# A change to a kernel

A Trainium2 kernel in raw Bass for eight cores. Each change is traced through the code before it is run; then its result is given, and at the end why.

## The inputs

From the reference program:

~~~python
D_MODEL = 1024
BATCH = 8
SEQ = 2048
DEPTH = 4
N_MIXERS = 2
N_A = (DEPTH + 1) // 2
N_B = DEPTH // 2
CONV_WIDTH = 31
POOL_WINDOWS = (2, 4, 8, 16)
N_POOL_GROUPS = len(POOL_WINDOWS)
POOL_GROUP = D_MODEL // N_POOL_GROUPS
D_FF = int(math.ceil(8 * D_MODEL / 3 / 256) * 256)
DN_ALPHA = float((2 * DEPTH) ** 0.25)
DN_BETA = float((8 * DEPTH) ** -0.25)
LN_EPS = 1e-5
kernel_name = "hybrid_conformer_conv_multiscale_pool_deepnorm"
def setup_inputs(seed: int = 0) -> dict:
    key = jax.random.key(seed)
    ks = jax.random.split(key, 24)
    f32 = jnp.float32
    D, C = D_MODEL, POOL_GROUP
    nrm = lambda k, shape, s: (jax.random.normal(k, shape, f32) * s).astype(f32)
    return {
        "x": nrm(ks[0], (BATCH, SEQ, D), 1.0),
        "a_w_in": nrm(ks[1], (N_A, D, 2 * D), D ** -0.5),
        "a_b_in": nrm(ks[2], (N_A, 2 * D), 0.01),
        "a_w_dw": nrm(ks[3], (N_A, CONV_WIDTH, 1, D), CONV_WIDTH ** -0.5),
        "a_b_dw": nrm(ks[4], (N_A, D), 0.01),
        "a_ln_g": 1.0 + nrm(ks[5], (N_A, D), 0.01),
        "a_ln_b": nrm(ks[6], (N_A, D), 0.01),
        "a_w_out": nrm(ks[7], (N_A, D, D), DN_BETA * D ** -0.5),
        "a_b_out": nrm(ks[8], (N_A, D), 0.01),
        "p_w": nrm(ks[9], (N_B, N_POOL_GROUPS, C, C), DN_BETA * C ** -0.5),
        "p_b": nrm(ks[10], (N_B, N_POOL_GROUPS, C), 0.01),
        "p_scale": 1.0 + nrm(ks[11], (N_B, D), 0.01),
        "ffn_w_gate": nrm(ks[12], (DEPTH, D, D_FF), D ** -0.5),
        "ffn_w_up": nrm(ks[13], (DEPTH, D, D_FF), D ** -0.5),
        "ffn_w_down": nrm(ks[14], (DEPTH, D_FF, D), DN_BETA * D_FF ** -0.5),
        "ln1_g": 1.0 + nrm(ks[15], (DEPTH, D), 0.01),
        "ln1_b": nrm(ks[16], (DEPTH, D), 0.01),
        "ln2_g": 1.0 + nrm(ks[17], (DEPTH, D), 0.01),
        "ln2_b": nrm(ks[18], (DEPTH, D), 0.01),
    }
~~~

## The kernel

This version passes the check below. Parts that the changes do not touch are left out, as marked.

~~~python
import contextlib
import numpy as np
import concourse.bass as bass
import concourse.mybir as mybir
from concourse.bass_utils import run_bass_kernel_spmd
F32 = mybir.dt.float32
BF16 = mybir.dt.bfloat16
AF = mybir.ActivationFunctionType
ALU = mybir.AluOpType
D = 1024
SEQ = 2048
NB = 8
DEPTH = 4
DFF = 2816
NJ = DFF // 128
HJ = NJ // 2
KW = 31
ALPHA = float((2 * DEPTH) ** 0.25)
EPS = 1e-5
POOL_W = (2, 4, 8, 16)
NS = 2 * DEPTH
NGU, NWD, NMR, NX8, NDD = 4, 3, 2, 3, 3
XG = 528
XR = 3 * XG + 524
C_ONE, C_PAR, C_MASK = 0, 128, 256
C_LN = C_MASK + 16
C_BO = C_LN + 128
C_BIN = C_BO + 16
C_CV = C_BIN + 32
C_PL = C_CV + 96
C_INV = C_PL + 32
NC = C_INV + 64
def is_conv(i):
    return (i // 2) % 2 == 0
def norm_slots(N, kind):
    out = [[("sum", N), ("mean", N), ("var", N), ("rstd", N), ("sub", N, 0), ("sub", N, 1)],
           [("sub", N, 2), ("sub", N, 3), ("mlt", N, 0), ("mlt", N, 1)],
           [(kind, N, 0), (kind, N, 1), ("mlt", N, 2), ("mlt", N, 3), ("sub", N, 4), ("sub", N, 5)],
           [(kind, N, 2), (kind, N, 3), ("sub", N, 6), ("sub", N, 7), ("mlt", N, 4), ("mlt", N, 5)],
           [("mlt", N, 6), ("mlt", N, 7)] + [(kind, N, c) for c in range(4, 8)]]
    return out
def ip(i, c):
    at = 3 if i == 1 else 1
    first = {0: [("w8", i, 0)] if i != 1 else [], at: [("xl", i, 0, 0), ("xl", i, 0, 1)], at + 1: [("xl", i, 1, 0)]}
    return [("ipg", i, c), ("ipv", i, c), ("glu", i, c)] + first.get(c, [])
def cv(i, c):
    nxt = [("w8", i, c + 1)] if c < 7 else [("w8", 1, 0)] if i == 0 else []
    nxt += [("xl", i, c + 1, 1)] * (c < 7) + [("xl", i, c + 2, 0)] * (c < 6)
    return [("cv", i, c)] + nxt + [("sqr", ("cl", i), c), ("acc", ("cl", i), c)]
def out_proj(i, d):
    N = ("n1", i)
    return [("out", i, d), ("sqr", N, d)] + ([("acc", N, d - 1)] if d else []) + ([("acc", N, 7)] if d == 7 else [])
def put(slots, first, parts):
    for q, part in enumerate(parts):
        slots[first + q] += part
def stage_slots(s):
    slots = []
    for h in range(2):
        slots += [[("gu", s, h * HJ + j)] for j in range(HJ)]
        if h == 1 and s == NS - 1:
            break
        for d in range(8):
            slots.append([("dn", s, h, d)])
            if h == 1:
                slots[-1] += [("sqr", ("n2", s), d)] + ([("acc", ("n2", s), d - 1)] if d else [])
    if s < NS - 1:
        slots[-1].append(("acc", ("n2", s), 7))
    i = s + 1
    if s:
        N = ("n2", s - 1)
        if s < NS - 1 and is_conv(i):
            put(slots, 0, norm_slots(N, "fin"))
            put(slots, 5, [[("fx", N, c) for c in range(4)], [("fx", N, c) for c in range(4, 8)]])
        else:
            put(slots, 0, norm_slots(N, "fx"))
    if s == NS - 1:
        return slots
    if s == 0:
        put(slots, 0, [cv(1, 0)[-2:] + cv(1, 1)[-2:] + cv(1, 2)] + [cv(1, c) for c in range(3, 8)])
        put(slots, 1, [[("xp", 1, 2 * q), ("xp", 1, 2 * q + 1)] for q in range(4)])
        put(slots, 7, norm_slots(("cl", 1), "fin"))
        first = 13
    elif is_conv(i):
        put(slots, 5, [ip(i, c) for c in range(8)])
        put(slots, 8, [cv(i, c) for c in range(8)])
        put(slots, 16, norm_slots(("cl", i), "fin"))
        first = 21
    else:
        parts = [("ph", i)] * (i % 2 == 0) + [("pl", i, g, part) for g in range(4) for part in range(g + 2)]
        put(slots, 5, [parts[2 * q:2 * q + 2] for q in range(8)])
        put(slots, 9, [[("pm", i, d)] for d in range(8)])
        put(slots, 13, [[("sqr", ("n1", i), d), ("acc", ("n1", i), d)] for d in range(8)])
        first = None
    if first is not None:
        put(slots, first, [out_proj(i, 2 * q) + out_proj(i, 2 * q + 1) for q in range(4)])
        put(slots, first + 4, norm_slots(("n1", i), "fin"))
    else:
        put(slots, 21, norm_slots(("n1", i), "fin"))
    return slots
def start_steps():
    out = [("cast", 0, c) for c in range(8)]
    for c in range(8):
        out += ip(0, c) + (cv(0, c - 2) if c > 1 else []) + [("xp", 0, c)]
        if 1 <= c <= 4:
            out += [("ldx", 2 * c - 2), ("ldx", 2 * c - 1)]
        if c >= 4:
            out += [("cast", 1, 2 * c - 8), ("cast", 1, 2 * c - 7)]
    out += ip(1, 0) + cv(0, 6) + ip(1, 1) + cv(0, 7)
    def some(kind, N, cs):
        return [(kind, N, c) for c in cs]
    def done(N, cs):
        return [x for c in cs for x in (("mlt", N, c), ("fin", N, c))]
    N = ("cl", 0)
    out += ip(1, 2)[:1] + [("sum", N), ("mean", N), ("var", N), ("rstd", N)] + some("sub", N, range(4)) + ip(1, 2)[1:]
    out += done(N, range(3)) + some("sub", N, (4,)) + ip(1, 3) + done(N, (3, 4)) + some("sub", N, (5, 6)) + ip(1, 4)
    out += done(N, (5, 6)) + some("sub", N, (7,)) + done(N, (7,)) + ip(1, 5)
    for d in range(8):
        out += out_proj(0, d)
    N = ("n1", 0)
    out += ip(1, 6)[:1] + [("sum", N), ("mean", N), ("var", N), ("rstd", N)] + some("sub", N, range(2)) + ip(1, 6)[1:]
    out += some("sub", N, (2,)) + done(N, range(2)) + some("sub", N, (3,)) + ip(1, 7) + cv(1, 0)[:-2]
    out += done(N, (2, 3)) + some("sub", N, range(4, 6)) + cv(1, 1)[:-2] + some("sub", N, (6, 7))
    out += some("mlt", N, range(4, 8)) + some("fin", N, range(4, 8))
    return out
def end_steps():
    out = []
    parts = [[] for _ in range(8)]
    for n in range(2):
        N = ("n2", NS - 1, n)
        for q in range(4):
            out += [("dq", n, q)]
            for d in (2 * q, 2 * q + 1):
                out += [("sqr", N, d)] + ([("acc", N, d - 1)] if d else [])
            out += ([("acc", N, 7)] if q == 3 else []) + parts[q]
        parts = norm_slots(N, "fx")
        parts = [parts[0], parts[1], parts[2], parts[3] + parts[4]]
    return out + [x for part in parts for x in part]
ORDER = start_steps() + [x for s in range(NS) for slot in stage_slots(s) for x in slot] + end_steps()
UNIT = {}
for _s in ORDER:
    if _s[0] == "gu":
        _names = [("gate",) + _s[1:], ("up",) + _s[1:]]
    elif _s[0] == "sum":
        _names = [("sumS", _s[1]), ("sumQ", _s[1])]
    elif _s[0] in ("dn", "dq", "ipg", "ipv", "cv", "out", "pm"):
        _names = [_s]
    else:
        _names = []
    for _n in _names:
        UNIT[_n] = len(UNIT)
def incs(step):
    kind = step[0]
    if kind in ("cast", "glu", "w8", "sub"):
        return {"v_" + kind: 1}
    if kind == "sqr":
        return {"a_sq": 1}
    if kind == "acc":
        return {"v_s": 1, "v_q": 1} if step[2] else {}
    if kind == "var":
        return {"v_t": 1}
    if kind == "rstd":
        return {"a_ln": 1, "a_rs": 1}
    if kind == "mlt":
        return {"v_mul": 1}
    if kind == "fin":
        return {"a_st": 1} if step[1][0] == "cl" else {"a_xb": 1}
    if kind in ("fx", "xp"):
        return {"a_x": 1}
    if kind == "ph":
        return {"v_pl": 1}
    if kind == "pl":
        g, part = step[2], step[3]
        if part == 0:
            return {"v_pl": 5}
        return {"v_pl": 4 if part == g + 1 and step[1] % 2 == 0 else 1}
    if kind == "pm":
        return {"v_pz": 1}
    return {}
AT = {}
_run = {}
for _s in ORDER:
    for _n, _i in incs(_s).items():
        _run[_n] = _run.get(_n, 0) + _i
        AT[_n, _s] = _run[_n]
MR = {}
MR_END = {}
X8I = {}
X8_CV = {}
DDI = {}
DDV = {}
for _s in ORDER:
    if _s[0] == "ipg" and _s[1] > 1 or _s[0] == "out" and _s[2] % 2 == 0 or _s[0] == "pm" and _s[2] == 0:
        MR_END[len(MR)] = {"ipg": ("ipv",) + _s[1:], "out": ("out", _s[1], _s[2] + 1), "pm": ("pm", _s[1], 7)}[_s[0]]
        MR[_s] = len(MR)
    if _s[0] == "xl":
        X8_CV[len(X8I)] = ("cv", _s[1], _s[2])
# ... lines 197 to 201 left out
GLUS = [_s for _s in ORDER if _s[0] == "glu"]
W8S = [_s for _s in ORDER if _s[0] == "w8"]
PMS = [_s for _s in ORDER if _s[0] == "pm"]
CLS = [_s[1] for _s in ORDER if _s[0] == "sum" and _s[1][0] == "cl"]
def pair(N):
    return N[1] % 2
def norm_row(N):
    return 2 * (N[1] // 2) + (0 if N[0] == "n1" else 1)
def out_of(i):
    return ("out", i, 7) if is_conv(i) else ("pm", i, 7)
def build():
    nc = bass.Bass("TRN2", target_bir_lowering=False, dynamic_dma_scratch_size=8192)
    CL, PL = (0, 2), (1, 3)
    def dram(name, shape, kind="ExternalInput"):
        return nc.dram_tensor(name, list(shape), F32, kind=kind).ap()
# ... lines 217 to 225 left out
    ud = nc.dram_tensor("ud", [2, 2, 8, 2, 16, 8, XG], BF16, kind="Internal")
    es = contextlib.ExitStack()
    with es:
        def sb(name, shape, dt=F32):
            return es.enter_context(nc.sbuf_tensor("sb_" + name, list(shape), dt))
        def sem(name):
            return es.enter_context(nc.semaphore("s_" + name))
        x = [sb(f"x{p}", [128, 8, 1024]) for p in range(2)]
        xb = [sb(f"xb{p}", [128, 8, 1024], BF16) for p in range(2)]
        h = sb("h", [128, HJ, 1024], BF16)
        gu = sb("gu", [128, NGU, 2048], BF16)
        wd = sb("wd", [128, NWD, HJ * 128], BF16)
        mr = sb("mr", [128, NMR, 2048], BF16)
# ... lines 239 to 251 left out
        hb = sb("hb", [128, 2, 8])
        sbp = sb("sbp", [128, 2, 8])
        ps = es.enter_context(nc.psum_tensor("ps", [128, 8, 512], F32))
        ones = cst[:, C_ONE:C_ONE + 128]
        par = cst[:, C_PAR:C_PAR + 128]
        mask = cst[:, C_MASK:C_MASK + 16]
        lnc = cst[:, C_LN:C_LN + 128].rearrange("p (n a c) -> p n a c", n=8, a=2)
        bo = cst[:, C_BO:C_BO + 16].rearrange("p (l c) -> p l c", l=2)
        bin_ = cst[:, C_BIN:C_BIN + 32].rearrange("p (l a c) -> p l a c", l=2, a=2)
        cvc = cst[:, C_CV:C_CV + 96].rearrange("p (l a c) -> p l a c", l=2, a=3)
        plc = cst[:, C_PL:C_PL + 32].rearrange("p (l a c) -> p l a c", l=2, a=2)
        inv = cst[:, C_INV:C_INV + 64].rearrange("p (g h c) -> p g h c", g=4, h=2)
        zz = sg[:].bitcast(BF16)[:, 0:256]
        w8f = w8[:].bitcast(F32).rearrange("p a b c -> p (a b c)")
        xh = w8f[:, 0:128].rearrange("p (c h n) -> p c h n", c=8, h=2)
        fx8 = w8f[:, 128:160].rearrange("p (c h n) -> p c h n", c=2, h=2)
        st = co[:].bitcast(BF16).rearrange("p a b -> p (a b)").rearrange("p (c n) -> p c n", c=8)
        xbf = [xb[p][:].bitcast(F32).rearrange("p a b -> p (a b)") for p in range(2)]
        ta = x8[:].bitcast(F32).rearrange("p a b c -> p (a b c)")[:, 0:2080].rearrange("p (c h n) -> p c h n", c=2, h=2)
        tb = [xbf[p][:, 0:2080].rearrange("p (c h n) -> p c h n", c=2, h=2) for p in range(2)]
        d_c, d_tab, d_z = sem("d_c"), sem("d_tab"), sem("d_z")
        d_x = [[sem(f"d_x{p}{c}") for c in range(8)] for p in range(2)]
        d_win = [sem(f"d_win{c}") for c in range(8)]
        d_gu = [sem(f"d_gu{n}") for n in range(NGU)]
        d_wd = [sem(f"d_wd{n}") for n in range(NWD)]
        d_mr = [sem(f"d_mr{n}") for n in range(NMR)]
        d_wt = [sem(f"d_wt{d}") for d in range(8)]
        d_dd = [sem(f"d_dd{n}") for n in range(NDD)]
        d_x8 = [sem(f"d_x8{n}") for n in range(NX8)]
        d_y = sem("d_y")
        full = [sem(f"full{n}") for n in range(4)]
        free = [sem(f"free{n}") for n in range(4)]
        v_z, v_k, v_cast, v_glu, v_w8, v_s, v_q, v_t, v_sub, v_mul, v_pl, v_pz = (
            sem(n) for n in ("v_z", "v_k", "v_cast", "v_glu", "v_w8", "v_s", "v_q", "v_t", "v_sub", "v_mul", "v_pl", "v_pz"))
        a_sq, a_ln, a_rs, a_st, a_xb, a_x = (sem(n) for n in ("a_sq", "a_ln", "a_rs", "a_st", "a_xb", "a_x"))
        NK = 4
        def bank(unit, n):
            return ps[:, 2 * (UNIT[unit] % 4) + n, :]
        def both(unit):
            b = 2 * (UNIT[unit] % 4)
            return ps[:, b:b + 2, :].rearrange("p a n -> p (a n)")
        def filled(unit):
            return full[UNIT[unit] % 4], UNIT[unit] // 4 + 1
        def emptied(unit):
            return free[UNIT[unit] % 4], UNIT[unit] // 4 + 1
        wdf = wd[:].rearrange("p a n -> p (a n)")
        def win_home(i, c):
            if i > 1:
                return mr[:, MR["ipg", i, c] % NMR, :]
            return mr[:, c, :] if c < 2 else gu[:, c - 2, :] if c < 6 else wdf[:, (c - 6) * 2048:(c - 5) * 2048]
        def ud_rows(i, c):
            return (((i // 4) * 2 + i % 2) * 8 + c) * 2 * 128 * XG
        def tail_home(d):
            if d < 3:
                return wd[:, (16 * NS - 8 + d) % NWD, :]
            if d < 7:
                return gu[:, (NJ * NS - 7 + d) % NGU, 0:HJ * 128]
            return mr[:, 0, 0:HJ * 128]
        def cols(N, t):
            return t[:, N[2] * 512:(N[2] + 1) * 512] if len(N) > 2 else t
        def norm_tile(N, c):
            p = pair(N)
            if N[0] != "cl":
                return cols(N, x[p][:, c, :])
            return co[:, c, :] if c < 4 else xbf[p][:, (c - 4) * 1024:(c - 3) * 1024]
        def norm_bufs(N):
            f = xbf[pair(N)]
            if N[0] == "cl":
                return [cs_sq[:]], cs_s[:], cs_q[:]
            return ([cols(N, f[:, 0:1024]), cols(N, f[:, 1024:2048])], cols(N, f[:, 2048:3072]),
                    cols(N, f[:, 3072:4096]))
        def stat(N, t):
            return t[:, 0:512] if N[0] == "cl" else t
        def sum_bank(N, name):
            u = (name, N)
            return bank(u, 0) if N[0] == "cl" or len(N) > 2 else both(u)
        block = es.enter_context(nc.Block())
        @block.tensor
        def _(e):
            def product(unit, lhs, rhs, n_k):
                for k in range(n_k):
                    for n in range(2):
                        ins = e.matmul(bank(unit, n), lhs(k), rhs(k, n), start=(k == 0), stop=(k == n_k - 1))
                return ins
            for step in ORDER:
                kind = step[0]
                if kind == "gu":
                    s, j = step[1], step[2]
                    p = s % 2
                    J = NJ * s + j
                    e.wait_ge(d_gu[J % NGU], 16 * (J // NGU + 1))
                    if j == 0:
                        for k in range(8):
                            e.wait_ge(a_xb, AT["a_xb", ("fin", ("n1", s), k)])
                    for half, name in enumerate(("gate", "up")):
                        u = (name, s, j)
                        e.wait_ge(free[UNIT[u] % 4], UNIT[u] // 4)
                        product(u, lambda k: gu[:, J % NGU, half * 1024 + k * 128:half * 1024 + (k + 1) * 128],
                                lambda k, n: xb[p][:, k, n * 512:(n + 1) * 512], 8).then_inc(full[UNIT[u] % 4], 1)
                elif kind == "dn":
                    s, hh, d = step[1:]
                    n_w = 16 * s + 8 * hh + d
                    e.wait_ge(d_wd[n_w % NWD], 16 * (n_w // NWD + 1))
                    e.wait_ge(free[UNIT[step] % 4], UNIT[step] // 4)
                    for k in range(HJ):
                        if d == 0:
                            e.wait_ge(*emptied(("up", s, hh * HJ + k)))
                        for n in range(2):
                            ins = e.matmul(bank(step, n), wd[:, n_w % NWD, k * 128:(k + 1) * 128],
                                           h[:, k, n * 512:(n + 1) * 512], start=(k == 0), stop=(k == HJ - 1))
                    ins.then_inc(full[UNIT[step] % 4], 1)
                elif kind == "dq":
                    n, q = step[1], step[2]
                    e.wait_ge(free[UNIT[step] % 4], UNIT[step] // 4)
                    for d in (2 * q, 2 * q + 1):
                        if n == 0:
                            e.wait_ge(d_wt[d], 16)
                        for k in range(HJ):
                            if n == 0 and d == 0:
                                e.wait_ge(*emptied(("up", NS - 1, HJ + k)))
                            ins = e.matmul(bank(step, d % 2), tail_home(d)[:, k * 128:(k + 1) * 128],
                                           h[:, k, n * 512:(n + 1) * 512], start=(k == 0), stop=(k == HJ - 1))
                    ins.then_inc(full[UNIT[step] % 4], 1)
                elif kind in ("ipg", "ipv"):
                    i, c = step[1], step[2]
# ... lines 377 to 384 left out
                    if UNIT[step] >= 4:
                        e.wait_ge(free[UNIT[step] % 4], UNIT[step] // 4)
                    for k in range(8):
                        if kind == "ipg" and c == 0 and i < 2:
                            e.wait_ge(v_cast, AT["v_cast", ("cast", i, k)])
                        elif kind == "ipg" and c == 0:
                            e.wait_ge(a_xb, AT["a_xb", ("fin", ("n2", i - 2), k)])
                        for n in range(2):
                            ins = e.matmul(bank(step, n), wi[:, off + k * 128:off + (k + 1) * 128],
                                           xb[p][:, k, n * 512:(n + 1) * 512], start=(k == 0), stop=(k == 7))
                    ins.then_inc(full[UNIT[step] % 4], 1)
                elif kind == "cv":
                    i, c = step[1], step[2]
                    e.wait_ge(v_w8, AT["v_w8", ("w8", i, c)])
                    e.wait_ge(free[UNIT[step] % 4], UNIT[step] // 4)
                    for r in range(2):
                        u = X8I[i, c, r]
                        e.wait_ge(d_x8[u % NX8], 16 * (u // NX8 + 1))
                        for m in range(4):
                            for g in range(4):
                                ins = e.matmul(bank(step, r)[g * 32:(g + 1) * 32, :],
                                               w8[:, (r * 4 + g) * 4 + m, :, :].rearrange("p a b -> p (a b)"),
                                               x8[:, u % NX8, g, 12 - 4 * m:12 - 4 * m + 512],
                                               start=(m == 0), stop=(m == 3))
                    ins.then_inc(full[UNIT[step] % 4], 1)
                elif kind == "sum":
                    N = step[1]
                    _, s_, q_ = norm_bufs(N)
                    for name, src, done in (("sumS", s_, v_s), ("sumQ", q_, v_q)):
                        u = (name, N)
                        e.wait_ge(done, AT["v_s" if name == "sumS" else "v_q", ("acc", N, 7)])
                        e.wait_ge(free[UNIT[u] % 4], UNIT[u] // 4)
                        for n in range(1 if len(N) > 2 else 2):
                            if N[0] == "cl":
                                ins = e.matmul(bank(u, 0), par, src[:, n * 512:(n + 1) * 512], start=(n == 0), stop=(n == 1))
                            else:
                                ins = e.matmul(bank(u, n), ones, src[:, n * 512:(n + 1) * 512], start=True, stop=True)
                        ins.then_inc(full[UNIT[u] % 4], 1)
                elif kind == "out":
                    i, d = step[1], step[2]
                    m = MR["out", i, d - d % 2]
                    e.wait_ge(d_mr[m % NMR], 16 * (m // NMR + 1))
                    e.wait_ge(free[UNIT[step] % 4], UNIT[step] // 4)
                    for k in range(8):
                        if d == 0 and k % 2 == 0:
                            for c in (k, k + 1):
                                q = DDI["fin", ("cl", i), c]
                                e.wait_ge(d_dd[q % NDD], DDV[q])
                        for n in range(2):
                            ins = e.matmul(bank(step, n), mr[:, m % NMR, (d % 2) * 1024 + k * 128:(d % 2) * 1024 + (k + 1) * 128],
                                           st[:, k, n * 512:(n + 1) * 512], start=(k == 0), stop=(k == 7))
                    ins.then_inc(full[UNIT[step] % 4], 1)
                elif kind == "pm":
                    i, d = step[1], step[2]
# ... lines 439 to 441 left out
                    e.wait_ge(v_pl, AT["v_pl", ("pl", i, g, g + 1)])
                    e.wait_ge(free[UNIT[step] % 4], UNIT[step] // 4)
                    product(step, lambda k: mr[:, m % NMR, (g * 2 + k) * 256 + (d % 2) * 128:(g * 2 + k) * 256 + (d % 2) * 128 + 128],
                            lambda k, n: st[:, 2 * g + k, n * 512:(n + 1) * 512], 2).then_inc(full[UNIT[step] % 4], 1)
        @block.scalar
        def _(e):
# ... lines 448 to 450 left out
            for step in ORDER:
                kind = step[0]
                if kind == "gu":
                    s, j = step[1], step[2]
                    u = ("gate", s, j)
                    e.wait_ge(*filled(u))
                    if prev_up is not None:
                        e.wait_ge(*emptied(prev_up))
                    else:
                        e.wait_ge(d_z, 32)
                    e.activation(out=sg[:], in_=both(u), func=AF.Silu).then_inc(free[UNIT[u] % 4], 1)
                    prev_up = ("up", s, j)
                elif kind == "ipg":
                    i, c = step[1], step[2]
# ... lines 465 to 468 left out
                    e.activation(out=th[:], in_=both(step), func=AF.Tanh, bias=hb[:, i // 4, c:c + 1],
                                 scale=0.5).then_inc(free[UNIT[step] % 4], 1)
                elif kind == "ipv":
                    i, c = step[1], step[2]
# ... lines 473 to 475 left out
                    e.activation(out=vv[:], in_=both(step), func=AF.Identity, bias=bin_[:, i // 4, 0, c:c + 1],
                                 scale=1.0).then_inc(free[UNIT[step] % 4], 1)
                elif kind == "cv":
                    i, c = step[1], step[2]
# ... lines 480 to 484 left out
                    z = norm_tile(("cl", i), c)
                    b = cvc[:, i // 4, 0, 2 * c:2 * c + 2]
                    e.activation(out=z[:, 0:512], in_=bank(step, 0), func=AF.Identity, bias=b[:, 0:1], scale=1.0)
                    e.activation(out=z[:, 512:1024], in_=bank(step, 1), func=AF.Identity, bias=b[:, 1:2],
                                 scale=1.0).then_inc(free[UNIT[step] % 4], 1)
                elif kind == "sqr":
                    N, c = step[1], step[2]
                    sq, s_, q_ = norm_bufs(N)
                    if N[0] == "n2":
                        e.wait_ge(*emptied(("dq", N[2], c // 2) if len(N) > 2 else ("dn", N[1], 1, c)))
                        if c == 0:
                            e.wait_ge(*filled(("up", N[1], NJ - 1)))
                    elif N[0] == "cl":
                        e.wait_ge(*emptied(("cv", N[1], c)))
                        if c == 0 and N[1]:
                            e.wait_ge(v_mul, AT["v_mul", ("mlt", CLS[CLS.index(N) - 1], 7)])
                    elif is_conv(N[1]):
                        e.wait_ge(*emptied(("out", N[1], c)))
# ... lines 503 to 506 left out
                    if c > len(sq):
                        e.wait_ge(v_q, AT["v_q", ("acc", N, c - len(sq))])
                    e.activation(out=sq[(c - 1) % len(sq)] if c else q_, in_=norm_tile(N, c),
                                 func=AF.Square).then_inc(a_sq, 1)
                elif kind == "mean":
                    N = step[1]
                    u = ("sumS", N)
                    e.wait_ge(*filled(u))
                    e.activation(out=stat(N, norm_bufs(N)[1]), in_=sum_bank(N, "sumS"), func=AF.Copy).then_inc(free[UNIT[u] % 4], 1)
                elif kind == "rstd":
                    N = step[1]
                    q_ = stat(N, norm_bufs(N)[2])
                    e.wait_ge(*emptied(("sumQ", N)))
                    e.activation(out=q_, in_=q_, func=AF.Ln, bias=EPS, scale=1.0).then_inc(a_ln, 1)
                    e.wait_ge(a_ln, AT["a_ln", step])
                    e.activation(out=q_, in_=q_, func=AF.Exp, scale=-0.5).then_inc(a_rs, 1)
                elif kind == "fin" and step[1][0] == "cl":
                    N, c = step[1], step[2]
                    n = DDI[step]
                    z = norm_tile(N, c)
                    ln = cvc[:, N[1] // 4, 1:3, 2 * c:2 * c + 2]
                    e.wait_ge(v_mul, AT["v_mul", ("mlt", N, c)])
                    if n >= NDD:
                        e.wait_ge(d_dd[n % NDD], DDV[n - NDD])
                    e.activation(out=dd[:, n % NDD, 0:512], in_=z[:, 0:512], func=AF.Silu, bias=ln[:, 1, 0:1], scale=ln[:, 0, 0:1])
                    e.activation(out=dd[:, n % NDD, 512:1024], in_=z[:, 512:1024], func=AF.Silu, bias=ln[:, 1, 1:2],
                                 scale=ln[:, 0, 1:2]).then_inc(a_st, 1)
                elif kind == "fin":
                    N, c = step[1], step[2]
                    p = pair(N)
                    ln = lnc[:, norm_row(N)]
                    e.wait_ge(v_mul, AT["v_mul", ("mlt", N, c if c < 4 else 7)])
                    e.activation(out=xb[p][:, c, :], in_=x[p][:, c, :], func=AF.Identity, bias=ln[:, 1, c:c + 1],
                                 scale=ln[:, 0, c:c + 1]).then_inc(a_xb, 1)
                elif kind == "fx":
                    N, c = step[1], step[2]
                    p = pair(N)
                    ln = (lnd if N[1] // 2 == 1 else lnc)[:, norm_row(N)]
                    e.wait_ge(v_mul, AT["v_mul", ("mlt", N, c)])
                    e.activation(out=norm_tile(N, c), in_=norm_tile(N, c), func=AF.Identity, bias=ln[:, 1, c:c + 1],
                                 scale=ln[:, 0, c:c + 1]).then_inc(a_x, 1)
                elif kind == "xp":
                    i, c = step[1], step[2]
                    e.wait_ge(v_cast, AT["v_cast", ("cast", i, c)])
                    e.activation(out=x[i][:, c, :], in_=x[i][:, c, :], func=AF.Identity, bias=bo[:, 0, c:c + 1],
                                 scale=ALPHA).then_inc(a_x, 1)
                elif kind == "pm":
                    i, d = step[1], step[2]
                    n = PMS.index(step)
                    e.wait_ge(*filled(step))
                    if n:
                        e.wait_ge(v_pz, n)
                    if d == 0:
                        e.wait_ge(v_glu, sum(1 for g in GLUS if g[1] < i))
                    e.activation(out=vv[:], in_=both(step), func=AF.Identity, bias=sbp[:, i // 4, d:d + 1],
                                 scale=plc[:, i // 4, 0, d:d + 1]).then_inc(free[UNIT[step] % 4], 1)
        @block.vector
        def _(e):
# ... lines 565 to 573 left out
            for step in ORDER:
                kind = step[0]
                if kind == "cast":
                    i, c = step[1], step[2]
                    e.wait_ge(d_x[i][c], 16)
                    e.tensor_copy(out=xb[i][:, c, :], in_=x[i][:, c, :]).then_inc(v_cast, 1)
                elif kind == "glu":
                    i, c = step[1], step[2]
# ... lines 582 to 588 left out
                elif kind == "w8":
# ... lines 590 to 592 left out
                    if n:
                        e.wait_ge(*filled(("cv",) + W8S[n - 1][1:]))
                    e.tensor_tensor(out=w8[:], in0=mask.unsqueeze(1).unsqueeze(3).to_broadcast([128, 32, 16, 2]),
                                    in1=tab[:, c, :, :].unsqueeze(2).to_broadcast([128, 32, 16, 2]),
                                    op=ALU.mult).then_inc(v_w8, 1)
                elif kind == "acc" and step[2]:
# ... lines 599 to 602 left out
                    elif N[0] == "cl":
                        e.wait_ge(*emptied(("cv", N[1], c)))
                    elif is_conv(N[1]):
                        e.wait_ge(*emptied(("out", N[1], c)))
                    else:
                        e.wait_ge(v_pz, AT["v_pz", ("pm", N[1], c)])
                    if c > 1:
                        e.wait_ge(v_s, AT["v_s", ("acc", N, c - 1)])
                    e.tensor_tensor(out=s_, in0=s_ if c > 1 else norm_tile(N, 0), in1=norm_tile(N, c), op=ALU.add).then_inc(v_s, 1)
                    e.wait_ge(a_sq, AT["a_sq", ("sqr", N, c)])
                    if c > 1:
                        e.wait_ge(v_q, AT["v_q", ("acc", N, c - 1)])
                    e.tensor_tensor(out=q_, in0=q_, in1=sq[(c - 1) % len(sq)], op=ALU.add).then_inc(v_q, 1)
                elif kind == "var":
                    N = step[1]
                    _, s_, q_ = norm_bufs(N)
                    mean, var = stat(N, s_), stat(N, q_)
                    u = ("sumQ", N)
                    e.wait_ge(*emptied(("sumS", N)))
                    e.wait_ge(*filled(u))
                    e.tensor_tensor(out=var, in0=mean, in1=mean, op=ALU.mult).then_inc(v_t, 1)
                    e.wait_ge(v_t, AT["v_t", step])
                    e.tensor_tensor(out=var, in0=sum_bank(N, "sumQ"), in1=var, op=ALU.subtract).then_inc(free[UNIT[u] % 4], 1)
                elif kind in ("sub", "mlt"):
                    N, c = step[1], step[2]
# ... lines 628 to 634 left out
                    else:
                        e.wait_ge(a_rs, AT["a_rs", ("rstd", N)])
                        e.wait_ge(v_sub, AT["v_sub", ("sub", N, c)])
                        e.tensor_tensor(out=z, in0=z, in1=t, op=ALU.mult).then_inc(v_mul, 1)
                elif kind == "out":
                    i, d = step[1], step[2]
                    p = i % 2
                    e.wait_ge(a_x, AT["a_x", ("xp", i, d) if i < 2 else ("fx", ("n2", i - 2), d)])
                    e.wait_ge(*filled(step))
                    e.tensor_tensor(out=x[p][:, d, :], in0=x[p][:, d, :], in1=both(step), op=ALU.add).then_inc(free[UNIT[step] % 4], 1)
                elif kind == "ph":
                    e.wait_ge(*filled(("cv", step[1] - 1, 7)))
                    e.memset(xh, 0.0).then_inc(v_pl, 1)
                elif kind == "pl":
# ... lines 649 to 658 left out
                    if part == 0:
                        if g == 0:
                            e.wait_ge(*filled(("cv", i - 1 if is_conv(i - 1) else i - 2, 7)))
                            e.wait_ge(*filled(out_of(i - 1)))
                        e.wait_ge(a_x, AT["a_x", ("fx", ("n2", i - 2), 2 * g + 1)])
# ... lines 664 to 687 left out
                elif kind == "pm":
# ... lines 689 to 691 left out
                    e.scalar_tensor_tensor(out=x[p][:, d, :], in0=x[p][:, d, :], scalar=ALPHA, in1=vv[:], op0=ALU.mult,
                                           op1=ALU.add).then_inc(v_pz, 1)
                elif kind == "gu":
                    s, j = step[1], step[2]
                    u = ("up", s, j)
                    hh = j // HJ
                    if j % HJ == 0 and s + hh:
                        e.wait_ge(*filled(("dn", s, 0, 7) if hh else ("dn", s - 1, 1, 7)))
                    e.wait_ge(*emptied(("gate", s, j)))
                    e.wait_ge(*filled(u))
                    e.tensor_tensor(out=h[:, j % HJ, :], in0=both(u), in1=sg[:], op=ALU.mult).then_inc(free[UNIT[u] % 4], 1)
                elif kind == "dq":
                    n, q = step[1], step[2]
                    row = lnd[:, norm_row(("n1", NS - 1))]
                    e.wait_ge(*filled(step))
                    e.wait_ge(*emptied(("dn", NS - 1, 0, 2 * q + 1)))
                    for d in (2 * q, 2 * q + 1):
                        xs = x[1][:, d, n * 512:(n + 1) * 512]
                        ins = e.scalar_tensor_tensor(out=xs, in0=bank(step, d % 2), scalar=row[:, 1, d:d + 1], in1=xs,
                                                     op0=ALU.add, op1=ALU.add)
                    ins.then_inc(free[UNIT[step] % 4], 1)
                elif kind == "dn":
                    s, hh, d = step[1:]
                    p = s % 2
                    xs = x[p][:, d, :]
                    row = lnd[:, norm_row(("n1", s))]
                    e.wait_ge(*filled(step))
                    if hh == 0:
                        if d % 4 == 0:
                            e.wait_ge(a_xb, AT["a_xb", ("fin", ("n1", s), d + 3)])
                        e.scalar_tensor_tensor(out=xs, in0=xs, scalar=row[:, 0, d:d + 1], in1=both(step), op0=ALU.mult,
                                               op1=ALU.add).then_inc(free[UNIT[step] % 4], 1)
                    else:
                        e.wait_ge(*emptied(("dn", s, 0, d)))
                        e.scalar_tensor_tensor(out=xs, in0=both(step), scalar=row[:, 1, d:d + 1], in1=xs, op0=ALU.add,
                                               op1=ALU.add).then_inc(free[UNIT[step] % 4], 1)
        @block.gpsimd
        def _(e):
            for step in ORDER:
                kind = step[0]
                if kind == "gu":
                    s, j = step[1], step[2]
                    J = NJ * s + j
                    if J < NGU:
                        e.wait_ge(*filled(("ipv", 1, 2 + J)))
                    else:
                        e.wait_ge(*filled(("up", (J - NGU) // NJ, (J - NGU) % NJ)))
                    e.dma_start(out=gu[:, J % NGU, :], in_=wgu_d[s // 2][j]).then_inc(d_gu[J % NGU], 16)
                elif kind == "dn":
                    s, hh, d = step[1:]
# ... lines 742 to 747 left out
                    e.dma_start(out=wd[:, n % NWD, :], in_=wd_d[s // 2][hh, d]).then_inc(d_wd[n % NWD], 16)
                elif kind == "ipg" and step[1] == 0:
                    c = step[2]
                    if c in (2, 3):
# ... lines 752 to 754 left out
                    e.dma_start(out=win_home(0, c), in_=win_d[0][c]).then_inc(d_win[c], 16)
                elif kind == "dq" and step[1] == 0:
                    for d in (2 * step[2], 2 * step[2] + 1):
                        if d < 3:
                            e.wait_ge(*filled(("dn", NS - 1, 0, 5 + d)))
                        elif d < 7:
                            e.wait_ge(*filled(("up", NS - 1, NJ - 7 + d)))
                        else:
                            e.wait_ge(*filled(out_of(NS - 1)))
# ... lines 764 to 771 left out
        def _(e):
# ... lines 773 to 779 left out
            for step in ORDER:
# ... lines 781 to 824 left out
                elif kind == "fx" and step[1][1] >= NS - 2:
                    N, c = step[1], step[2]
                    e.wait_ge(a_x, AT["a_x", step])
                    e.dma_start(out=cols(N, y_d[pair(N), :, c * 1024:(c + 1) * 1024]), in_=norm_tile(N, c)).then_inc(d_y, 16)
            e.wait_ge(d_y, 16 * 24)
    return nc
def _rows(v):
    v = np.asarray(v, np.float32)
    return np.moveaxis(v.reshape(v.shape[:-1] + (8, 128)), -1, 0)
def _strips(v):
    v = np.asarray(v, np.float32)
    v = v.reshape(v.shape[:-1] + (8, 16, 2, 4))
    v = np.moveaxis(v, (-1, -3), (0, 1))
    v = np.repeat(v.reshape((64,) + v.shape[2:]), 2, axis=0)
    return v.reshape(v.shape[:-2] + (16,))
# ... lines 840 to 847 left out
    ln = np.stack([np.stack([f(inputs[f"ln{w}_g"]), f(inputs[f"ln{w}_b"])], 1) for w in (1, 2)], 1).reshape(8, 2, D)
# ... lines 849 to 887 left out
_CACHE = {}
def _get_nc():
    if "nc" not in _CACHE:
        _CACHE["nc"] = build()
    return _CACHE["nc"]
# ... lines 893 to 909 left out
~~~

## The check

Each version is built for the chip and then run in the instruction-level simulator with its race detector on. The run must end, and the outputs must be finite and agree with the reference within bounds. A version can fail by a data race, a semaphore race, a deadlock, NaN or inf, wrong values, a read of memory that it has not written, or a refusal by the build. The simulator fills memory that was never written with NaN and refuses most reads of bytes that still belong to an earlier tile.

## Change 1, to the kernel above

~~~diff
--- before.py
+++ after.py
@@ -57,6 +57,8 @@
     slots = []
     for h in range(2):
         slots += [[("gu", s, h * HJ + j)] for j in range(HJ)]
+        if s == 0 and h == 0:
+            slots[1].append(("cv", 1, 1))
         if h == 1 and s == NS - 1:
             break
         for d in range(8):
@@ -116,11 +118,12 @@
     out += done(N, (5, 6)) + some("sub", N, (7,)) + done(N, (7,)) + ip(1, 5)
     for d in range(8):
         out += out_proj(0, d)
-    N = ("n1", 0)
-    out += ip(1, 6)[:1] + [("sum", N), ("mean", N), ("var", N), ("rstd", N)] + some("sub", N, range(2)) + ip(1, 6)[1:]
-    out += some("sub", N, (2,)) + done(N, range(2)) + some("sub", N, (3,)) + ip(1, 7) + cv(1, 0)[:-2]
-    out += done(N, (2, 3)) + some("sub", N, range(4, 6)) + cv(1, 1)[:-2] + some("sub", N, (6, 7))
-    out += some("mlt", N, range(4, 8)) + some("fin", N, range(4, 8))
+    A, B = ("n1", 0, 0), ("n1", 0, 1)
+    out += ip(1, 6)[:1] + [("sum", A), ("mean", A), ("var", A), ("rstd", A)] + some("sub", A, range(4)) + ip(1, 6)[1:]
+    out += [("sum", B), ("mean", B), ("var", B), ("rstd", B)] + done(A, range(4)) + some("sub", A, range(4, 8))
+    out += ip(1, 7) + cv(1, 0)[:-2] + some("mlt", A, range(4, 8)) + some("fin", A, range(4, 8))
+    out += [("gu4", 0)] + some("sub", B, range(8)) + done(B, range(4)) + some("mlt", B, range(4, 8))
+    out += some("fin", B, range(4, 8)) + cv(1, 1)[1:-2]
     return out
 def end_steps():
     out = []
@@ -138,7 +141,9 @@
 ORDER = start_steps() + [x for s in range(NS) for slot in stage_slots(s) for x in slot] + end_steps()
 UNIT = {}
 for _s in ORDER:
-    if _s[0] == "gu":
+    if _s[0] == "gu4":
+        _names = [(_k, 0, _j) for _j in range(2) for _k in ("gate", "up")]
+    elif _s[0] == "gu" and _s[1:] not in ((0, 0), (0, 1)):
         _names = [("gate",) + _s[1:], ("up",) + _s[1:]]
     elif _s[0] == "sum":
         _names = [("sumS", _s[1]), ("sumQ", _s[1])]
@@ -335,7 +340,23 @@
                 return ins
             for step in ORDER:
                 kind = step[0]
-                if kind == "gu":
+                if kind == "gu4":
+                    for n in range(2):
+                        for j in range(2):
+                            if n == 0:
+                                e.wait_ge(d_gu[j], 16)
+                            for half, name in enumerate(("gate", "up")):
+                                u = (name, 0, j)
+                                if n == 0:
+                                    e.wait_ge(free[UNIT[u] % 4], UNIT[u] // 4)
+                                for k in range(8):
+                                    if j == 0 and half == 0:
+                                        e.wait_ge(a_xb, AT["a_xb", ("fin", ("n1", 0, n), k)])
+                                    ins = e.matmul(bank(u, n), gu[:, j, half * 1024 + k * 128:half * 1024 + (k + 1) * 128],
+                                                   xb[0][:, k, n * 512:(n + 1) * 512], start=(k == 0), stop=(k == 7))
+                                if n == 1:
+                                    ins.then_inc(full[UNIT[u] % 4], 1)
+                elif kind == "gu" and step[1:] not in ((0, 0), (0, 1)):
                     s, j = step[1], step[2]
                     p = s % 2
                     J = NJ * s + j
@@ -412,7 +433,7 @@
                     _, s_, q_ = norm_bufs(N)
                     for name, src, done in (("sumS", s_, v_s), ("sumQ", q_, v_q)):
                         u = (name, N)
-                        e.wait_ge(done, AT["v_s" if name == "sumS" else "v_q", ("acc", N, 7)])
+                        e.wait_ge(done, AT["v_s" if name == "sumS" else "v_q", ("acc", N[:2] if N[0] == "n1" else N, 7)])
                         e.wait_ge(free[UNIT[u] % 4], UNIT[u] // 4)
                         for n in range(1 if len(N) > 2 else 2):
                             if N[0] == "cl":
@@ -536,7 +557,7 @@
                     p = pair(N)
                     ln = lnc[:, norm_row(N)]
                     e.wait_ge(v_mul, AT["v_mul", ("mlt", N, c if c < 4 else 7)])
-                    e.activation(out=xb[p][:, c, :], in_=x[p][:, c, :], func=AF.Identity, bias=ln[:, 1, c:c + 1],
+                    e.activation(out=cols(N, xb[p][:, c, :]), in_=norm_tile(N, c), func=AF.Identity, bias=ln[:, 1, c:c + 1],
                                  scale=ln[:, 0, c:c + 1]).then_inc(a_xb, 1)
                 elif kind == "fx":
                     N, c = step[1], step[2]
@@ -718,7 +739,7 @@
                     e.wait_ge(*filled(step))
                     if hh == 0:
                         if d % 4 == 0:
-                            e.wait_ge(a_xb, AT["a_xb", ("fin", ("n1", s), d + 3)])
+                            e.wait_ge(a_xb, AT["a_xb", ("fin", ("n1", s) if s else ("n1", 0, 1), d + 3)])
                         e.scalar_tensor_tensor(out=xs, in0=xs, scalar=row[:, 0, d:d + 1], in1=both(step), op0=ALU.mult,
                                                op1=ALU.add).then_inc(free[UNIT[step] % 4], 1)
                     else:
~~~

### Trace

1. The hunks in order.
 - `stage_slots`: for `s == 0 and h == 0`, `slots[1]` gains `("cv", 1, 1)`.
 - `start_steps`: the norm `("n1", 0)` splits into column halves A `("n1",0,0)` and B `("n1",0,1)`. `("gu4", 0)` goes between them, and the last entry becomes `cv(1, 1)[1:-2]`.
 - `UNIT`: `gu4` names the four gate and up units of j = 0, 1. The `gu` steps (0,0) and (0,1) name none.
 - Tensor `gu4`: uses slots `gu[:, 0:2]`, four PSUM bank pairs, `d_gu`, `a_xb`, `full` and `free`.
 - Tensor `sum`: the key is cut to `N[:2]` for n1.
 - Scalar `fin`: writes `cols(N, xb[p][:, c, :])` from `norm_tile(N, c)`.
 - Vector `dn`: the `a_xb` key becomes `("n1", 0, 1)` at s = 0.

2. Keys and operands. `acc` steps stay under `("n1", 0)`, and `N[:2]` of A and B gives that key. `incs` gives `fin` of either half one `a_xb`, so `AT["a_xb", ("fin", ("n1",0,n), k)]` exists for n = 0, 1 and k = 0..7. Stage 0 no longer reads `("fin", ("n1",0), k)` in the printed tensor code, because that `gu` branch is skipped. `sum_bank` returns one 512-column bank for a three-part N, which is one 2 KiB bank. The key changes close.

3. PSUM in `gu4`. The four units are consecutive, so they take all four pairs. The half n = 0 writes the even bank of each pair and n = 1 the odd bank. Each bank gets one start at k = 0 and a stop at k = 7, so no group shares a bank with another open group. `full` rises once per unit, after the n = 1 matmul. The Trainium skill's TensorE page says matmuls complete in program order, so that increment covers the n = 0 half too. The free waits are made at n = 0 for each unit. This place closes.

4. Where do the statistics of B live while `fin` of A runs? `norm_bufs` for n1 returns parts of `f = xbf[0]`, which is `xb[0]` viewed as fp32: 8 x 1024 bf16 are 4096 fp32 per partition. Channel c of `xb[0]` is therefore f[512c : 512c+512].
 - A: mean at f[2048:2560] (channel 4), rstd at f[3072:3584] (channel 6).
 - B: mean at f[2560:3072] (channel 5), rstd at f[3584:4096] (channel 7).

5. `fin` of A writes columns 0:512 in bf16, which are f[512c : 512c+256].
 - c = 0..3: within f[0:1792], the old square buffers. These were consumed before `acc` 7, which `sum` waited for. Closed.
 - c = 4: f[2048:2304], A's own mean. It waits for `mlt` A 7, after all subs of A. Closed.
 - c = 5: f[2560:2816], the first half of B's mean.
 - c = 6: f[3072:3328], A's own rstd, closed by the same wait.
 - c = 7: f[3584:3840], the first half of B's rstd.

6. When is B's mean read? The order is `mlt` A 4..7, `fin` A 4..7, `gu4`, then `some("sub", B, range(8))`. On VectorE, `sub` B 0 follows `mlt` A 7, with no step of its own between. On ScalarE, `fin` A 4 and `fin` A 5 are released by that same `mlt` A 7, through `e.wait_ge(v_mul, AT["v_mul", ("mlt", N, c if c < 4 else 7)])`. So ScalarE writes f[2560:2816] while VectorE reads f[2560:3072] for eight subs.

7. Does anything order them? The wait of `fin` names only half A. Lines 628 to 634 would hold any wait of `sub` and are left out, but they are unchanged and served a code in which `fin` always followed every `sub` of its norm, so the printed lines show no wait on `a_xb` there. If a wait did put `fin` A 5 ahead, the subs would read bf16 activations as means. B's rstd has the same fault: the printed `mlt` waits are `a_rs` and `v_sub`, neither of which covers `fin` A 7. The engines run in parallel and synchronise only through semaphores, as the skill's architecture page says. Two unordered accesses to one range of SBUF follow.

8. The new place of cv(1,1). `slots[0]` is `[gu(0,0)]` and `slots[1]` is `[gu(0,1), cv(1,1)]` before `put(slots, 0, ...)`. That call then adds to slot 0 the steps sqr and acc of ("cl",1) 0, sqr and acc of ("cl",1) 1, and cv(1,2). So cv(1,2) and `sqr` 1 both precede cv(1,1) in `ORDER`.

9. The consequence on the queues. `cv(1, 1)[1:-2]` is `w8(1,2)` with two `xl`. Vector `w8(1,2)` waits for `filled(("cv", 1, 1))`, since W8S puts w8(1,1) before it. Tensor reaches cv(1,2) first and waits for `v_w8` of w8(1,2). cv(1,1) is behind it, with unit U0+5 against U0+4 for cv(1,2), if U0 is the first unit of `gu4`. Earlier units give `full[(U0+5) % 4]` only (U0+5)//4 increments, one too few, so neither side moves. ScalarE is stuck likewise: `sqr` 1 waits `emptied(("cv", 1, 1))`, which its own later step increments.

10. The remaining places. `gu` slots 0 and 1 are loaded under `J < NGU` waits for `ipv` 2 and 3 of mixer 1, before `gu4`, and `d_gu[j] >= 16` is right for each. Vector `dn` waits for `fin` of B at d + 3, and `a_xb` is cumulative, so A is covered.

11. Weighing. Two faults stand. The hang at cv(1,1) is certain but comes after B's normalisation. The overlap of `fin` A 5 with the subs of B comes before it in the run, on data that executes whatever follows. The race detector should meet the unordered write over B's mean first; the hang is the second candidate, should the race not be reported when it occurs.

Verdict before the run: it fails with a data race (chance of passing: 2 in 100).

### Result

The version failed with a data race.

~~~text
RaceCondition: Single-core race (core 0)
WRITE(sb_xb0) without proper synchronization with prior op READ(sb_xb0) which is DVE instruction #129, but this WRITE is only synchronized with DVE instructions through #121.
Prior Instruction I-15147 : DVE TensorTensor out=[dt.float32@sb_x0_set+7680:[[8192, 128], [1, 512]]] in=[dt.float32@sb_x0_set+7680:[[8192, 128], [1, 512]], dt.float32@sb_xb0_set+2560:[[4096, 128], [1, 512]]] op=AluOpType.subtract  update:S[s_v_sub]++1
Current Instruction I-13090 : ACT Activation out=[dt.bfloat16@sb_xb0_set+5120:[[8192, 128], [1, 512]]] in=[dt.float32@sb_x0_set+5120:[[8192, 128], [1, 512]], dt.float32@sb_cst_set+285:[[640, 128], [1, 1]], dt.float32@sb_cst_set+277:[[640, 128], [1, 1]], 0] func=ActivationFunctionType.Identity  update:S[s_a_xb]++1
Prior Instruction Traceback:
  File
~~~

## Trying a fix

Steps 4 to 6 found it: `sb_xb0_set+5120` is `fin` A 5, fp32 `+2560` is B's mean, `x0+7680` makes #129 `sub` B 7, and #121 is `mlt` A 7. Both statistics need storage outside `xb[0]`; step 9's inverted `cv(1,1)` goes to `slots[0]`.

~~~diff
--- before.py
+++ after.py
@@ -59,5 +59,5 @@
         slots += [[("gu", s, h * HJ + j)] for j in range(HJ)]
         if s == 0 and h == 0:
-            slots[1].append(("cv", 1, 1))
+            slots[0].append(("cv", 1, 1))
         if h == 1 and s == NS - 1:
             break
@@ -324,4 +324,6 @@
             if N[0] == "cl":
                 return [cs_sq[:]], cs_s[:], cs_q[:]
+            if N[:2] == ("n1", 0):
+                return [f[:, 0:1024], f[:, 1024:2048]], cols(N, cs_s[:]), cols(N, cs_q[:])
             return ([cols(N, f[:, 0:1024]), cols(N, f[:, 1024:2048])], cols(N, f[:, 2048:3072]),
                     cols(N, f[:, 3072:4096]))
~~~

`cs_s` and `cs_q` are idle between `mlt` 7 of ("cl",0) and `sqr` 0 of ("cl",1). The wait for `out` 0 orders the first reuse, and `fin` B's wait for `mlt` B 7 the second. `cv(1,1)` now follows `gu(0,0)`, which frees its bank, and precedes `cv(1,2)` and `sqr` 1. The hidden lines of `sub` and `mlt` likely use `norm_bufs`; that and unseen uses of the buffers are the main risk. Chance of passing: 84 in 100.

The patched version passed the check.

The pass confirms both hunks together and neither alone, and the patched version was not run on a chip. It cures the overlap without an added wait; of the change it gives up only the slot of `cv(1,1)`, now before `gu(0,1)`. "Both statistics need storage outside `xb[0]`" is too strong: by the printed code, waits of `fin` A 5 and 7 for B's reads would also do (not run). The forecast's guess about the left-out lines of `sub` and `mlt` remains unread.

## Why change 1 failed

The rule is a write-after-read across two engines. A write needs a wait that covers every earlier read of its bytes, also the reads by another norm. Before the change one norm covered all 1024 columns, so the wait of `fin` 4 to 7 for `mlt` 7 stood behind every read of its statistics.

The second rule: an engine takes its steps in `ORDER`, so the step that fills or empties a bank must come before any step of that queue which waits, even indirectly, for it.

A chip would be exposed to the overlap too: the Trainium skill's architecture overview says the engines run in parallel and synchronise only through semaphores. Subs of B could subtract activations instead of the mean (not run).

The trace in hindsight. The forecast before the run was right. Steps 4 to 6 decided it.

One clause of step 7 is false: "`fin` always followed every `sub` of its norm". The old order has `done(N, range(2)) + some("sub", N, (3,))`; of the norm ("n1", 0), only `fin` 4 to 7 followed all subs. The finding survives. In step 5, "consumed before `acc` 7" is one step early: `acc` 7 itself reads the last square through `in1=sq[(c - 1) % len(sq)]`. `sum` waits for that add, so the case stays closed.

Step 7 left open whether a left-out wait of `sub` ordered the two. The message settles that for the pair it names. The overlap of `fin` A 7 with B's rstd was not run alone; the patched version removes it along with the first, since both statistics now lie in `cs_s` and `cs_q`.

The hang of steps 8 and 9 recounts correctly, with the index `n` of `w8` unprinted, but no run showed it. The patched version issues `cv(1,1)` in slot 0, ahead of `sqr` 1 and `cv(1,2)`, and passes.

To carry over. When a normalisation is split into halves whose statistics share a buffer with its output, map each output write of the first half onto the second half's statistics, and check that the write's wait covers the second half's reads.
